# A change to a kernel

A Trainium2 kernel in raw Bass. Each change is traced through the code before it is run; then its result is given, and at the end why.

## The inputs

From the reference program:

~~~python
D_MODEL = 1024
BATCH = 1
SEQ = 256
DEPTH = 1
ROPE_THETA = 10000.0
NORM_EPS = 1e-6
Q_BLOCK = 128
MLA_HEADS = 8
MLA_NOPE_DIM = 64
MLA_ROPE_DIM = 32
MLA_QK_DIM = MLA_NOPE_DIM + MLA_ROPE_DIM
MLA_V_DIM = 64
MLA_Q_LORA = 768
MLA_KV_LORA = 256
MLA_WIDTH = MLA_HEADS * MLA_V_DIM
DIFF_HEADS = 4
DIFF_HEAD_DIM = 64
DIFF_V_DIM = 2 * DIFF_HEAD_DIM
DIFF_WIDTH = DIFF_HEADS * DIFF_V_DIM
N_BRANCHES = 2
IN_WIDTH = MLA_Q_LORA + MLA_KV_LORA + MLA_ROPE_DIM + 3 * DIFF_WIDTH + N_BRANCHES * D_MODEL
N_EXPERTS = 32
TOP_K = 4
D_EXPERT = D_MODEL
SWIGLU_ALPHA = 1.702
SWIGLU_LIMIT = 7.0
kernel_name = 'hybrid_mla_diffattn_gated_moe'
~~~

The reference program's inputs, by name, type and shape:

~~~text
x: float32 [1, 256, 1024]
attn_norm: float32 [1, 1024]
w_in: float32 [1, 1024, 4640]
mla_q_lat_norm: float32 [1, 768]
mla_kv_lat_norm: float32 [1, 256]
mla_w_uq: float32 [1, 768, 768]
mla_w_ukv: float32 [1, 256, 1024]
mla_q_norm: float32 [1, 96]
mla_k_norm: float32 [1, 96]
diff_q_norm: float32 [1, 64]
diff_k_norm: float32 [1, 64]
diff_lambda_q1: float32 [1, 64]
diff_lambda_k1: float32 [1, 64]
diff_lambda_q2: float32 [1, 64]
diff_lambda_k2: float32 [1, 64]
diff_subln: float32 [1, 128]
w_branch_mla: float32 [1, 512, 1024]
w_branch_diff: float32 [1, 512, 1024]
w_out: float32 [1, 1024, 1024]
ffn_norm: float32 [1, 1024]
w_router: float32 [1, 1024, 32]
b_router: float32 [1, 32]
w_mlp1: float32 [1, 32, 1024, 2048]
b_mlp1: float32 [1, 32, 2048]
w_mlp2: float32 [1, 32, 1024, 1024]
b_mlp2: float32 [1, 32, 1024]
~~~

## The kernel

This version passes the check below. Parts that the changes do not touch are left out, as marked.

~~~python
import math
from contextlib import ExitStack
import numpy as np
import concourse.bass as bass
from concourse import mybir
F32 = mybir.dt.float32
F32R = mybir.dt.float32r
I32 = mybir.dt.int32
ALU = mybir.AluOpType
ACT = mybir.ActivationFunctionType
AX = mybir.AxisListType
P = 128
SEQ, D = 256, 1024
NM = SEQ // P
KD = D // P
EPS = 1e-6
HA, NOPE, ROPE_A, VA = 8, 64, 32, 64
QK_A = NOPE + ROPE_A
Q_LORA, KV_LORA = 768, 256
KQ, KKV = Q_LORA // P, KV_LORA // P
HD, DD = 4, 64
SUB, DV = 2 * HD, 2 * DD
WA, WD = HA * VA, HD * DV
LAMBDA_INIT = 0.8 - 0.6 * math.exp(-0.3 * 0)
E, TOP_K, F = 32, 4, D
# ... lines 26 to 35 left out
HALF = 512
# ... lines 37 to 42 left out
ONCE = (3, 6)
# ... lines 44 to 49 left out
FAR = 1024.0
# ... lines 51 to 63 left out
HEAD = head_chunks()
NHEAD = len(HEAD)
# ... lines 66 to 68 left out
def slot_of(n):
    if n - NHEAD in ONCE:
        return WIDE + ONCE.index(n - NHEAD)
    return ring_place(n) % WIDE
def lap_of(n):
    return 1 if n - NHEAD in ONCE else ring_place(n) // WIDE + 1
# ... lines 75 to 81 stand in the diff
            return ctx.enter_context(nc.sbuf_tensor(name, [parts, cols], dt))
        sems = {}
        def sem(name):
            if name not in sems:
                sems[name] = ctx.enter_context(nc.semaphore(name))
            return sems[name]
# ... lines 88 to 93 left out
        tok_r = sb("tok_r", NM * D)
# ... lines 95 to 101 left out
        qkd_r, soft_r = late_r[:, 0:NM * 2 * WD], late_r[:, NM * 2 * WD:]
        v3 = lambda t, a: t.rearrange("p (a b) -> p a b", a=a)
        acc = v3(acc_r[:], NM)
# ... lines 105 to 112 left out
        dv, va = v3(v_r[:, 0:NM * WD], NM), v_r[:, NM * WD:].rearrange("p (m h d) -> p m h d", m=NM, h=HA)
        latT = v3(latT_r, KQ + KKV)
        o_raw = latT_r.rearrange("p (m h d) -> p m h d", m=NM, h=SUB)
        dqkT = v3(tok_r[:], SUB)
# ... lines 117 to 123 stand in the diff
        b1_sb, b2_sb = qkT_r[0:E, 0:2 * F], qkT_r[0:E, 2 * F:2 * F + D]
        hot_0 = 3 * D
        onehot = qkT_r[:, hot_0:hot_0 + NM * P].rearrange("p (m e s) -> p m e s", m=NM, e=2)
        gated = qkT_r[:, hot_0 + NM * P:hot_0 + 2 * NM * P].rearrange("p (m e s) -> p m e s", m=NM, e=2)
        gatedT = qkT_r[:, hot_0 + 2 * NM * P:hot_0 + 3 * NM * P]
        pick = qkT_r[0:E, hot_0 + 3 * NM * P:hot_0 + 3 * NM * P + P].rearrange("p (e s) -> p e s", e=2)
        xT = v3(feat_r[:, 0:KD * P], KD)
        glu, sig, lin, act_out = (v3(gate_r[:, i * D:(i + 1) * D], 2) for i in range(4))
        aT = [v3(soft_r[:, i * HALF:(i + 1) * HALF], 4) for i in range(2)]
        y_sb = soft_r[:, D:2 * D]
        fold = sb("fold", E)
# ... lines 135 to 141 stand in the diff
        eye32 = sb("eye32", COLS, parts=E)
        place, weight = sb("place", NM * COLS), sb("weight", NM * COLS)
        place_v, weight_v = v3(place[:], NM), v3(weight[:], NM)
        eps = sb("eps", 1)
        ssq = sb("ssq", 64)
        rstd = sb("rstd", 64)
# ... lines 148 to 150 left out
        logit_v = v3(logit[:], NM)
# ... lines 152 to 154 left out
        chosen, expd = sb("chosen", NM * E), sb("expd", NM * E)
        chosen_v, expd_v = v3(chosen[:], NM), v3(expd[:], NM)
        negtop, gsum, grec = sb("negtop", NM), sb("gsum", NM), sb("grec", NM)
# ... lines 158 to 161 left out
        bank = [ctx.enter_context(nc.psum_tensor(f"bank{i}", [P, HALF], F32)) for i in range(8)]
        landed = [sem(f"landed{s}") for s in range(WIDE + len(ONCE))]
        head_landed = [sem(f"head_landed{s}") for s in range(HEAD_RING)]
        ring_used = sem("ring_used")
# ... lines 166 to 184 left out
        def load_expert_chunk(eng, n, c, pair):
            eng.dma_start(slot(n), expert_w[pair, c]).then_inc(landed[slot_of(n)], 16)
        def gain(ap, n):
            return ap.rearrange("(a n) -> a n", a=1).broadcast_to([P, n])
        tab_v = tab.rearrange("p (m c) -> p m c", m=NM)
        def norm_rotate(eng, name, qk, m, n, width, r, gains, rot, tab0, tmp):
# ... lines 191 to 197 left out
            tt = eng.tensor_tensor
            tt(t4, t4, r.unsqueeze(2).broadcast_to([P, 2 * n, width]), ALU.mult).then_inc(sem(f"{name}_normed"), 1)
            eng.wait_ge(sem(f"{name}_normed"), m + 1)
            for i in range(2):
                g = gains[:, i * width:(i + 1) * width].unsqueeze(1).broadcast_to([P, n, width])
                tt(t4[:, i * n:(i + 1) * n], t4[:, i * n:(i + 1) * n], g, ALU.mult).then_inc(sem(f"{name}_scaled"), 1)
            eng.wait_ge(sem(f"{name}_scaled"), 2 * m + 2)
            for dst, x_, by in ((a, x1, cos), (b, x2, sin), (c, x2, cos), (d, x1, sin)):
                tt(dst, x_, by, ALU.mult).then_inc(sem(f"{name}_rotated"), 1)
# ... lines 207 to 211 left out
        def _(sp):
# ... lines 213 to 219 left out
                    sp.dma_start(rows_sb[:], rows).then_inc(sem("small_landed"), 16)
# ... lines 221 to 224 left out
            def load_pair(i, pair, cycle):
                for c in range(JOB_CHUNKS):
# ... lines 227 to 240 left out
                    elif place == 1:
                        sp.wait_ge(sem("qka_turned"), HA)
                        sp.wait_ge(sem("o_turned"), 4)
                    else:
                        sp.wait_ge(ring_used, min(NHEAD - HEAD_RING + 2 * (place - EXTRA + 1), NHEAD))
# ... lines 246 to 251 left out
            for i in range(2 * NM):
                m, c = i % 2, slice((i // 2) * HALF, (i // 2 + 1) * HALF)
                sp.wait_ge(sem("acc_added"), 4 * (PAIRS - 1) + i + 1)
                sp.dma_start(out[m * P:(m + 1) * P, c], acc[:, m, c]).then_inc(sem("stored"), 16)
# ... lines 256 to 258 left out
            with sp.Fori(1, ROUNDS) as r:
                with sp.If(most > r * SLOTS):
# ... lines 261 to 264 left out
                    for m in range(NM):
                        sp.dma_start(out[m * P:(m + 1) * P, :], acc[:, m]).then_inc(sem("stored"), 16)
# ... lines 267 to 269 left out
        def _(pool):
            pool.memset(ident[:], 0.0).then_inc(sem("const_set"), 1)
            pool.memset(before[:], 1.0).then_inc(sem("const_set"), 1)
            pool.memset(ones[:], 1.0).then_inc(sem("const_set"), 1)
            pool.memset(mask[:], 0.0).then_inc(sem("const_set"), 1)
            pool.memset(eye32[:], 0.0).then_inc(sem("const_set"), 1)
            pool.memset(eps[:], EPS).then_inc(sem("const_set"), 1)
            pool.memset(weight[:], 0.0).then_inc(sem("const_set"), 1)
            pool.memset(fold[:], 0.0).then_inc(sem("const_set"), 1)
# ... lines 279 to 281 left out
            for c in (0, 2 * P):
                pool.affine_select(out=mask[:, c:c + P], in_=mask[:, c:c + P], compare_op=ALU.is_ge, fill=-BIG,
                                   base=0, pattern=[[-1, P]], channel_multiplier=1).then_inc(sem("tables_ready"), 1)
            pool.affine_select(out=before[:], in_=before[:], compare_op=ALU.is_gt, fill=0.0, base=0,
                               pattern=[[1, P]], channel_multiplier=-1).then_inc(sem("tables_ready"), 1)
            pool.affine_select(out=eye32[:, 0:ROUNDS * E], in_=eye32[:, 0:ROUNDS * E], compare_op=ALU.not_equal,
                               fill=1.0, base=0, pattern=[[0, ROUNDS], [-1, E]], channel_multiplier=1)\
                .then_inc(sem("tables_ready"), 1)
            for q in range(4):
                pool.affine_select(out=fold[:], in_=fold[:], compare_op=ALU.not_equal, fill=1.0, base=-E * q,
                                   pattern=[[-1, E]], channel_multiplier=1).then_inc(sem("folded"), 1)
                pool.wait_ge(sem("folded"), q + 1)
            pool.iota(iota[:], pattern=[[1, SLOTS]], base=int(FAR), channel_multiplier=0,
                      allow_small_or_imprecise_dtypes=True).then_inc(sem("tables_ready"), 1)
# ... lines 296 to 299 left out
            for m in range(NM):
                r = rstd[:, 40 + HD * m:40 + HD * (m + 1)].unsqueeze(2).broadcast_to([P, HD, DV])
                pool.tensor_tensor(o_b[:, m], o_b[:, m], r, ALU.mult).then_inc(sem("ob_normed"), 1)
            pool.wait_ge(sem("sub_gain_scaled"), 1)
            for m in range(NM):
# ... lines 305 to 310 stand in the diff
                return pe.transpose(dst, src, ident[0:rows, 0:rows])
            def arrive(n):
                pe.wait_ge(head_landed[n % HEAD_RING], 16 * (n // HEAD_RING + 1))
            def split_part(banks, n, ks, ms=range(NM)):
                name, k0, nk, _, cols = HEAD[n]
                i = SPLIT.index(n)
                first = 4 if name == "w_ba" else 0
                kmax = KD if name in ("w_in", "w_out") else 4
                pe.wait_ge(sem("lo_ready"), 2 * i + (2 if ks[-1] == k0 + nk - 1 else 1))
                hi, lo = (v3(v, nk) for v in split_views(i))
                for m in ms:
                    for k in ks:
                        for left, right in ((0, hi), (0, lo), (1, hi)):
                            mm = pe.matmul(banks[m][:, 0:cols], featT[left][:, first + k, m * P:(m + 1) * P], right[:, k - k0, :],
                                           start=(k == 0 and left == 0 and right is hi),
# ... lines 326 to 331 stand in the diff
            pe.wait_ge(sem("ident_ready"), 1)
            for m in range(NM):
                pe.wait_ge(sem("xg_ready"), m + 1)
                for k in range(KD):
                    mm = turn(bank[2 * m + k // 4][:, (k % 4) * P:(k % 4 + 1) * P], xn[:, m, k * P:(k + 1) * P])
# ... lines 337 to 364 left out
            for i in range(KQ // 2):
# ... lines 366 to 372 left out
                mm.then_inc(ring_used, 1)
# ... lines 374 to 382 left out
            mm.then_inc(ring_used, 1)
# ... lines 384 to 438 left out
                mm.then_inc(sem("o_turned"), 1)
# ... lines 440 to 482 left out
            for m in range(NM):
# ... lines 484 to 486 left out
                mm.then_inc(sem("o_turned"), 1)
            split_product((bank[4], bank[5]), (chunk_index("w_bd", 0, HALF),))
            pe.wait_ge(sem("featT_ready"), 8)
            def turn_half(src, h, done, ready):
                for m in range(NM):
                    pe.wait_ge(ready, 2 * h + m + 1)
                    for i in range(4):
                        k = 4 * h + i
                        mm = turn(bank[4 + 2 * h + m][:, i * P:(i + 1) * P], src[:, m, k * P:(k + 1) * P])
                    mm.then_inc(done, 1)
            split_product((bank[0], bank[1]), (chunk_index("w_ba", 0, 0),))
            split_part((bank[2], bank[3]), chunk_index("w_ba", 0, HALF), range(HD), (0,))
            turn_half(merged, 0, sem("merged_turned"), sem("merged_ready"))
            split_part((bank[2], bank[3]), chunk_index("w_ba", 0, HALF), range(HD), (1,))
            n = chunk_index("w_out", 0, 0)
            pe.wait_ge(sem("featT_ready"), 10)
            split_part((bank[0], bank[1]), n, range(KD // 2), (0,))
            turn_half(merged, 1, sem("merged_turned"), sem("merged_ready"))
# ... lines 505 to 542 stand in the diff
                                   skip_group_check=True)
                mm.then_inc(sem("counts"), 1)
                for m in range(NM):
                    mm = turn(bank[2][0:E, SEQ + m * P:SEQ + (m + 1) * P], weight_v[:, m, 0:E])
                mm.then_inc(sem("weights_turned"), 1)
            def gather():
                for k in range(KD):
                    for m in range(NM):
                        mm = pe.matmul(bank[6 + k // 4][:, (k % 4) * P:(k % 4 + 1) * P], t_sb[:, m, k * P:(k + 1) * P],
                                       onehot[:, m].rearrange("p e s -> p (e s)"),
                                       start=(m == 0), stop=(m == 1), skip_group_check=True)
                    if k % 4 == 3:
                        mm.then_inc(sem("gathered"), 1)
# ... lines 556 to 567 left out
            def pair(i, cycle, first=False, second=False):
                j = 2 * cycle + i
                for f in range(2):
                    if not (first and f == 0):
                        if not first:
                            pe.wait_ge(sem("acc_added"), 4 * j - 2 + 2 * f)
                        start_u(f, j)
                    for k in range(KD):
                        if f == 0 and k % 4 == 0:
                            pe.wait_ge(sem("xT_copied"), 2 * j + k // 4 + 1)
# ... lines 578 to 587 stand in the diff
                            pe.wait_ge(sem("act_ready0"), j + 1)
                            turn_act(0)
                for k in range(KD):
                    if k % 4 == 0:
# ... lines 592 to 602 left out
                    if k % 2:
                        mm.then_inc(ring_used, 1)
# ... lines 605 to 613 left out
                    if k == 3:
                        pe.wait_ge(sem("aT_copied1"), j + 1)
                        pe.wait_ge(sem("onehot_ready"), j + 2)
# ... lines 617 to 621 left out
                for h in range(2):
                    pe.wait_ge(sem(f"y_copied{h}"), j + 1)
                    for m in range(NM):
                        if second:
                            pe.matmul(bank[2 * h + m][:], weightT[:, m * P:(m + 1) * P], b2_sb[:, h * HALF:(h + 1) * HALF],
# ... lines 627 to 635 stand in the diff
                pair(0, j)
                pair(1, j)
            most = pe.value_load(fullest_i[0:1, 0:1], min_val=0, max_val=SEQ)
            with pe.Fori(1, ROUNDS) as r:
# ... lines 640 to 644 left out
        def _(act):
            act.dma_start(g_attn, gain(attn_norm, D)).then_inc(sem("gain_landed"), 16)
# ... lines 647 to 652 left out
            def split_hi(i):
                n = SPLIT[i]
                act.wait_ge(head_landed[n % HEAD_RING], 16 * (n // HEAD_RING + 1))
                if i >= BUFFERS:
                    act.wait_ge(ring_used, SPLIT[i - BUFFERS] + 1)
                _, _, nk, _, cols = HEAD[n]
                act.copy(split_views(i)[0], head_slot(n, nk * cols)).then_inc(sem("hi_ready"), 1)
# ... lines 660 to 669 left out
            act.activation(ssq[:, 0:NM], ssq[:, 0:NM], ACT.Sqrt, bias=eps[:], scale=1.0 / D).then_inc(sem("x_rooted"), 1)
# ... lines 671 to 675 left out
            for u, c0 in enumerate((O_Q, O_Q + Q_LORA // 2, O_KV)):
                split_hi(2 * u + 3)
                act.wait_ge(ring_used, chunk_index("w_in", 4, c0) + 1)
# ... lines 679 to 691 left out
            act.activation(ssq[:, 4:6], ssq[:, 4:6], ACT.Sqrt, bias=eps[:], scale=1.0 / Q_LORA).then_inc(sem("lat_rooted"), 1)
            act.activation(ssq[:, 6:8], ssq[:, 6:8], ACT.Sqrt, bias=eps[:], scale=1.0 / KV_LORA).then_inc(sem("lat_rooted"), 1)
            split_hi(9)
            act.wait_ge(ring_used, chunk_index("w_in", 4, O_DQ) + 1)
# ... lines 696 to 737 left out
            for m in range(NM):
                if m:
                    act.wait_ge(sem("qka_summed"), m)
                act.activation(squares, qka[:, m].rearrange("p a b -> p (a b)"), ACT.Square).then_inc(sem("qka_squared"), 1)
            act.wait_ge(sem("qka_summed"), NM)
            for m in range(NM):
                act.activation(rstd[:, 16 * m + 8:16 * m + 24], ssq[:, 16 * m + 8:16 * m + 24], ACT.Sqrt, bias=eps[:],
                               scale=1.0 / QK_A).then_inc(sem("qka_rooted"), 1)
# ... lines 746 to 748 left out
            def oT_copy(i):
                act.wait_ge(sem("o_turned"), i + 1)
                act.wait_ge(ring_used, chunk_index("w_bd", 0, 0))
                k = 4 * (i // 2)
                act.copy(featT[0][:, k:k + 4, (i % 2) * P:(i % 2 + 1) * P], v3(bank[i][:], 4)).then_inc(sem("featT_hi"), 1)
            def exps(s):
# ... lines 755 to 757 left out
                for m in range(NM):
                    c = slice(0, P) if m == 0 else slice(P, 3 * P)
                    act.activation(probs[:, s % 2, c], scored[:, s % 2, c], ACT.Exp, bias=nmax[:, 2 * s + m:2 * s + m + 1],
                                   accum_out=sums[:, 2 * s + m:2 * s + m + 1]).then_inc(sem("exped"), 1)
            def probsT_copy(s):
# ... lines 763 to 765 left out
                act.copy(probsT[:, s % 2], bank[2 + s % 2][:, 0:3 * P]).then_inc(sem("probsT_copied"), 1)
            def gates_copy(s):
                if s % 4 == 3:
                    g = s // 4
                    act.wait_ge(ring_used, chunk_index("w_in", 4, O_GATE + g * HALF) + 1)
                    for m in range(NM):
                        act.activation(gates[:, m, g * HALF:(g + 1) * HALF], bank[6 + m][:], ACT.Copy,
                                       scale=rstd[:, m:m + 1]).then_inc(sem("gates_copied"), 1)
            act.wait_ge(sem("lat_ready"), 4)
            for lo, hi in ((0, SUB), (SUB, SUB + HA)):
                if lo:
                    for p_ in range(0, HA, 2):
                        i = QKA_ORDER[p_]
                        act.wait_ge(sem("qka_turned"), p_ + 1)
                        act.copy(qkaT[0:QK_A, 2 * i:2 * i + 2, :], v3(bank[p_][0:QK_A, :], 2)).then_inc(sem("qkaT_copied0"), 1)
                for s in range(lo, hi + 1):
                    if s < hi:
                        exps(s)
                    if s == 0:
                        act.wait_ge(ring_used, chunk_index("w_in", 4, O_DV) + 1)
# ... lines 786 to 795 left out
                    if s == SUB + 1:
                        for m in range(NM):
                            act.wait_ge(sem("ob_diffed"), m + 1)
                            act.activation(tok_r[:, m * WD:(m + 1) * WD], o_b[:, m].rearrange("p a b -> p (a b)"),
                                           ACT.Square).then_inc(sem("ob_squared"), 1)
                    if s == SUB + 3:
                        act.wait_ge(sem("ob_summed"), NM)
                        act.activation(ssq[:, 40:40 + 2 * HD], ssq[:, 40:40 + 2 * HD], ACT.Sqrt, bias=eps[:],
                                       scale=1.0 / DV).then_inc(sem("ob_rooted"), 1)
            act.wait_ge(sem("scores"), SUB + HA)
# ... lines 806 to 812 stand in the diff
                act.activation(gates[:, m], gates[:, m], ACT.Sigmoid).then_inc(sem("gates_ready"), 1)
            oT_copy(2)
            oT_copy(3)
# ... lines 816 to 824 left out
            load_expert_chunk(act, NHEAD + ONCE[0], ONCE[0], 0)
            split_hi(26)
            split_hi(27)
# ... lines 828 to 859 stand in the diff
            def pair(j, first=False):
                for f in range(2):
                    act.wait_ge(sem(f"glu_ready{f}"), j + 1)
                    act.activation(sig[:, f], glu[:, f], ACT.Sigmoid, scale=ALPHA).then_inc(sem(f"sig_ready{f}"), 1)
                    act.wait_ge(sem(f"act_turned{f}"), j + 1)
                    act.wait_ge(ring_used, JOB_CHUNKS * j + NHEAD)
                    act.copy(aT[f], v3(bank[6 + f][:], 4)).then_inc(sem(f"aT_copied{f}"), 1)
                act.wait_ge(sem("gated_turned"), j + 1)
                if not first:
                    act.wait_ge(sem("scattered"), 4 * j)
                else:
                    act.wait_ge(sem("weights_turned"), 1)
# ... lines 872 to 878 stand in the diff
            with act.Fori(1, PAIRS) as j:
                pair(j)
            act.wait_ge(sem("counted"), 1)
            most = act.value_load(fullest_i[0:1, 0:1], min_val=0, max_val=SEQ)
# ... lines 883 to 887 left out
        def _(dve):
            chain = [0]
            def link(ins):
                chain[0] += 1
                ins.then_inc(sem("dve_chain"), 1)
                dve.wait_ge(sem("dve_chain"), chain[0])
            tt, ts, stt = dve.tensor_tensor, dve.tensor_scalar, dve.scalar_tensor_tensor
            dve.memset(logit_v[:, :, E:], -SENTINEL).then_inc(sem("sentinels"), 1)
            dve.wait_ge(sem("gain_landed"), 16)
            for m in range(NM):
                dve.wait_ge(sem(f"x_landed{m}"), 16)
                tt(xn[:, m], acc[:, m], g_attn, ALU.mult).then_inc(sem("xg_ready"), 1)
            def split_lo(i, halves=(0, 1)):
# ... lines 901 to 904 left out
                for a in halves:
                    c = slice(a * nk * cols // 2, (a + 1) * nk * cols // 2)
                    tt(lo[:, c], head_slot(n, nk * cols)[:, c], hi[:, c], ALU.subtract).then_inc(sem("lo_ready"), 1)
            def turned_lo(i, k, m, b, before):
                dve.wait_ge(sem("featT_hi"), before + i + 1)
# ... lines 910 to 916 left out
            for i in range(1, 9):
                if i == 3:
                    dve.wait_ge(sem("x_rooted"), 1)
                    dve.reciprocal(rstd[:, 0:NM], ssq[:, 0:NM]).then_inc(sem("x_inverted"), 1)
                split_lo(i)
            dve.wait_ge(sem("small_landed"), 16)
            link(tt(scratch_m[:, 0:2 * DD], lam_in[:, 0:2 * DD], lam_in[:, 2 * DD:], ALU.mult))
            dve.tensor_reduce(lam[:, 0:2], v3(scratch_m[:, 0:2 * DD], 2), AX.X, ALU.add).then_inc(sem("lambda_summed"), 1)
# ... lines 925 to 927 left out
            for m in range(NM):
                stt(qlat[:, m], qlat[:, m], rstd[:, 4 + m:5 + m], g_qlat, ALU.mult, ALU.mult).then_inc(sem("lat_ready"), 1)
# ... lines 930 to 948 left out
            def scale_mask(s):
# ... lines 950 to 952 left out
                scale = DD ** -0.5 if s < SUB else QK_A ** -0.5
# ... lines 954 to 967 left out
            dve.wait_ge(sem("tables_ready"), TABLES)
            for s in range(SUB + 1):
# ... lines 970 to 977 left out
                if s < NM:
                    dve.wait_ge(sem("qka_rooted"), s + 1)
                    r = rstd[:, 8 + 16 * s:24 + 16 * s]
                    dve.reciprocal(r, r).then_inc(sem("qka_inverted"), 1)
            for p_ in range(1, HA, 2):
                i = QKA_ORDER[p_]
                dve.wait_ge(sem("qka_turned"), p_ + 1)
                dve.tensor_copy(qkaT[0:QK_A, 2 * i:2 * i + 2, :], v3(bank[p_][0:QK_A, :], 2)).then_inc(sem("qkaT_copied1"), 1)
# ... lines 986 to 988 left out
            ts(g_sub, g_sub, 1.0 - LAMBDA_INIT, None, ALU.mult).then_inc(sem("sub_gain_scaled"), 1)
            pairs = o_raw.rearrange("p m (h a) d -> p m h a d", a=2)
            def diff_piece(s):
# ... lines 992 to 997 left out
                elif s == SUB + 2:
                    for m in range(NM):
                        dve.wait_ge(sem("ob_squared"), m + 1)
                        dve.tensor_reduce(ssq[:, 40 + HD * m:40 + HD * (m + 1)], v3(tok_r[:, m * WD:(m + 1) * WD], HD),
                                          AX.X, ALU.add).then_inc(sem("ob_summed"), 1)
                elif s == SUB + 4:
                    dve.wait_ge(sem("ob_rooted"), 1)
                    dve.reciprocal(rstd[:, 40:48], ssq[:, 40:48]).then_inc(sem("ob_inverted"), 1)
# ... lines 1006 to 1016 left out
            def gate(name, h, g0, b0):
                dve.wait_ge(ring_used, chunk_index(name, 0, h * HALF) + 1)
                for m in range(NM):
                    g = gates[:, m, g0 + h * HALF:g0 + (h + 1) * HALF]
                    tt(g, bank[b0 + m][:], g, ALU.mult).then_inc(sem("branch_gated"), 1)
# ... lines 1022 to 1028 left out
            for h in range(2):
                gate("w_ba", h, 0, 2 * h)
                dve.wait_ge(sem("branch_gated"), 6 + 2 * h)
                for m in range(NM):
                    c = slice(h * HALF, (h + 1) * HALF)
                    tt(merged[:, m, c], gates[:, m, c], gates[:, m, D + c.start:D + c.stop], ALU.add)\
                        .then_inc(sem("merged_ready"), 1)
                if h == 1:
                    split_lo(25)
                for m in range(NM):
# ... lines 1039 to 1095 stand in the diff
                link(dve.tensor_reduce(gsum[:, m:m + 1], expd_v[:, m], AX.X, ALU.add))
                link(dve.reciprocal(grec[:, m:m + 1], gsum[:, m:m + 1]))
                ts(weight_v[:, m, 0:E], expd_v[:, m], grec[:, m:m + 1], None, ALU.mult).then_inc(sem("weights_ready"), 1)
            def onehots(j):
                for m in range(NM):
                    ins = tt(onehot[:, m], iota_b, spread(place_v[:, m, bass.ds(2 * j, 2)]), ALU.is_equal)
# ... lines 1102 to 1104 left out
            def pair(j, first=False):
                dve.wait_ge(sem("onehot_ready"), j + 1)
# ... lines 1107 to 1110 left out
                for m in range(NM):
                    ins = tt(gated[:, m], onehot[:, m], spread(weight_v[:, m, bass.ds(2 * j, 2)]), ALU.mult)
                ins.then_inc(sem("gated_ready"), 1)
                dve.wait_ge(sem("gathered"), 2 * j + 2)
                dve.wait_ge(sem("gated_ready"), j + 1)
                onehots(j + 1).then_inc(sem("onehot_ready"), 1)
                for f in range(2):
                    dve.wait_ge(ring_used, JOB_CHUNKS * j + NHEAD + KD // 2 * (f + 1))
                    if not first:
                        dve.wait_ge(sem(f"act_turned{f}"), j)
                    ts(glu[:, f], bank[2 * f][:], LIMIT, None, ALU.min).then_inc(sem(f"glu_ready{f}"), 1)
                    ts(lin[:, f], bank[2 * f + 1][:], LIMIT, -LIMIT, ALU.min, ALU.max).then_inc(sem(f"lin_ready{f}"), 1)
                    dve.wait_ge(sem(f"glu_ready{f}"), j + 1)
                    dve.wait_ge(sem(f"lin_ready{f}"), 2 * j + 1)
                    stt(lin[:, f], lin[:, f], 1.0, glu[:, f], ALU.add, ALU.mult).then_inc(sem(f"lin_ready{f}"), 1)
                    dve.wait_ge(sem(f"lin_ready{f}"), 2 * j + 2)
                    dve.wait_ge(sem(f"sig_ready{f}"), j + 1)
                    tt(act_out[:, f], lin[:, f], sig[:, f], ALU.mult).then_inc(sem(f"act_ready{f}"), 1)
                picks(j + 1).then_inc(sem("pick_ready"), 1)
                if first:
# ... lines 1131 to 1136 stand in the diff
                    h, m = i // 2, i % 2
                    dve.wait_ge(sem("scattered"), 4 * j + i + 1)
                    a = acc[:, m, h * HALF:(h + 1) * HALF]
                    tt(a, bank[i][:], a, ALU.add).then_inc(sem("acc_added"), 1)
            pair(0, first=True)
            dve.memset(place_v[:, :, ROUNDS * E:], 0.0).then_inc(sem("place_pad"), 1)
            for m in range(NM):
                for r in range(1, ROUNDS):
                    ts(place_v[:, m, r * E:(r + 1) * E], place_v[:, m, 0:E], -float(SLOTS * r), None, ALU.add)\
                        .then_inc(sem("placed"), 1)
                    dve.tensor_copy(weight_v[:, m, r * E:(r + 1) * E], weight_v[:, m, 0:E]).then_inc(sem("placed"), 1)
            dve.wait_ge(sem("placed"), NM + 2 * NM * (ROUNDS - 1))
# ... lines 1149 to 1153 left out
            with dve.Fori(1, ROUNDS) as r:
                with dve.If(most > r * SLOTS):
                    dve.wait_ge(sem("stored"), 16 * 2 * NM + 16 * NM * (r - 1))
                    dve.sem_inc(sem("rounds_begun"), 1)
                    with dve.Fori(0, PAIRS) as p_:
                        pair(r * PAIRS + p_)
# ... lines 1160 to 1166 stand in the diff
        inv = (1.0 / (np.float32(10000.0) ** (np.arange(0, dim, 2, dtype=np.float32) / np.float32(dim)))).astype(np.float32)
        ang = np.arange(SEQ, dtype=np.float32)[:, None] * inv[None, :]
        cols += [np.cos(ang).astype(np.float32), np.sin(ang).astype(np.float32)]
    tabs = np.concatenate(cols, axis=1)
    return np.ascontiguousarray(tabs.reshape(NM, P, -1).transpose(1, 0, 2).reshape(P, -1))
# ... lines 1172 to 1177 left out
def expert_weights(w1, w2):
    up = w1.reshape(PAIRS, 2, KD, P, 2, 2, HALF).transpose(0, 5, 2, 3, 1, 4, 6).reshape(PAIRS, 2 * KD, P, SLOT)
    down = w2.reshape(PAIRS, 2, KD, P, D).transpose(0, 2, 3, 1, 4).reshape(PAIRS, KD, P, SLOT)
    chunks = np.concatenate([up, down], axis=1)
    return chunks.reshape(PAIRS, JOB_CHUNKS, 2, P, SLOT).transpose(0, 1, 3, 2, 4).reshape(PAIRS, JOB_CHUNKS, P, DOUBLE)
def row_params(a):
# ... lines 1184 to 1196 stand in the diff
    laid["rows"] = row_params(a)
    arrays = {f"in_{name}": value for name, value in laid.items()}
    args = [nc.dram_tensor(f"in_{name}", value.shape, F32, kind="ExternalInput").ap() for name, value in laid.items()]
    out = nc.dram_tensor("out_h", [SEQ, D], F32, kind="ExternalOutput").ap()
    build(nc, *args, out)
    r = _run(nc, [arrays], core_ids=[0])
    return r.results[0]["out_h"].reshape(1, SEQ, D)
~~~

## The check

Each version is built for the chip and then run in the instruction-level simulator with its race detector on. The run must end, and the outputs must be finite and agree with the reference within bounds. A version can fail by a data race, a semaphore race, a deadlock, NaN or inf, wrong values, a read of memory that it has not written, or a refusal by the build. The simulator fills memory that was never written with NaN and refuses most reads of bytes that still belong to an earlier tile.

## Change 1, to the kernel above

~~~diff
--- before.py
+++ after.py
@@ -75,7 +75,7 @@
 HEAD_AT = [P * sum(nk * cols for _, _, nk, _, cols in HEAD[:n]) for n in range(NHEAD)]
 def chunk_index(matrix, k, c0):
     return next(n for n, (w, k0, nk, c, _) in enumerate(HEAD) if (w, c) == (matrix, c0) and k0 <= k < k0 + nk)
-def build(nc, x, attn_norm, q_lat_norm, kv_lat_norm, ffn_norm, b1, b2, head_w, expert_w, rows, out):
+def build(nc, x, attn_norm, q_lat_norm, kv_lat_norm, b1, b2, head_w, expert_w, rows, out):
     ctx = ExitStack()
     with ctx:
         def sb(name, cols, dt=F32, parts=P):
@@ -117,7 +117,6 @@
         qkaT = v3(qkT_r[:], 2 * HA)
         squares = qkT_r[:, 0:2 * HA * QK_A]
         o_b = qkd_r[:, 0:NM * WD].rearrange("p (m h d) -> p m h d", m=NM, h=HD)
-        g_ffn = soft_r[:, 0:D]
         merged, t_sb, tT = xn, xn, v3(feat_r[:], KD)
         soft = v3(soft_r, 6)
         scored, probs, probsT = soft[:, 0:2], soft[:, 2:4], soft[:, 4:6]
@@ -135,7 +134,7 @@
         partial = sb("partial", SEQ)
         rows_sb = sb("rows_sb", sum(ROW_PARTS))
         cuts = [sum(ROW_PARTS[:i]) for i in range(len(ROW_PARTS) + 1)]
-        tab, g_qkd, g_qka, lam_in, g_sub, b_rt, w_rt = (rows_sb[:, a:b] for a, b in zip(cuts, cuts[1:]))
+        tab, g_qkd, g_qka, lam_in, g_sub, b_rt, w_rt, g_ffn = (rows_sb[:, a:b] for a, b in zip(cuts, cuts[1:]))
         ident, before, ones = sb("ident", P), sb("before", P), sb("ones", P)
         mask = sb("mask", 3 * P)
         iota = sb("iota", SLOTS)
@@ -305,6 +304,9 @@
                 pool.wait_ge(sem("ob_normed"), m + 1)
                 pool.tensor_tensor(o_b[:, m], o_b[:, m], g_sub.unsqueeze(1).broadcast_to([P, HD, DV]), ALU.mult)\
                     .then_inc(sem("ob_ready"), 1)
+            pool.wait_ge(sem("small_landed"), 16)
+            pool.tensor_tensor(v3(w_rt, KD), v3(w_rt, KD), g_ffn.unsqueeze(2).broadcast_to([P, KD, E]), ALU.mult)\
+                .then_inc(sem("router_scaled"), 1)
         @block.tensor
         def _(pe):
             def turn(dst, src, rows=P):
@@ -326,6 +328,8 @@
                                            stop=(k == kmax - 1 and left == 1), skip_group_check=True)
                 if ks[-1] == k0 + nk - 1 and ms[-1] == NM - 1:
                     mm.then_inc(ring_used, 1)
+                elif ks[-1] == kmax - 1 and (name, HEAD[n][3]) == ("w_out", HALF):
+                    mm.then_inc(sem("h_first"), 1)
             def split_product(banks, chunks):
                 for n in chunks:
                     split_part(banks, n, range(HEAD[n][1], HEAD[n][1] + HEAD[n][2]))
@@ -505,38 +509,69 @@
             split_part((bank[0], bank[1]), n, range(KD // 2), (1,))
             pe.wait_ge(sem("featT_ready"), 12)
             split_product((bank[0], bank[1]), (n + 1,))
-            split_product((bank[2], bank[3]), (n + 2, n + 3))
-            def start_u(f, j):
+            wr = v3(w_rt, KD)
+            def h_turn(h, m):
+                pe.wait_ge(sem("h_ready"), 2 * h + m + 1)
+                for i in range(4):
+                    k = 4 * h + i
+                    mm = turn(bank[4 + 2 * h + m][:, i * P:(i + 1) * P], acc[:, m, k * P:(k + 1) * P])
+                mm.then_inc(sem("t_turned"), 1)
+            def part_logits(i, c):
+                for q in range(4):
+                    k = 4 * i + q
+                    mm = pe.matmul(bank[4][q * E:(q + 1) * E, c], wr[:, k, :], tT[:, k, c],
+                                   start=(i == 0), stop=(i == 1), skip_group_check=True)
+                return mm
+            def logits(m):
+                pe.wait_ge(sem("partial_copied"), m + 1)
+                pe.matmul(bank[5][:, m * E:(m + 1) * E], partial[:, m * P:(m + 1) * P], fold[:],
+                          start=True, stop=True, skip_group_check=True).then_inc(sem("logits"), 1)
+            def first_gather(m, ks):
+                for k in ks:
+                    mm = pe.matmul(bank[6 + k // 4][:, (k % 4) * P:(k % 4 + 1) * P], t_sb[:, m, k * P:(k + 1) * P],
+                                   onehot[:, m].rearrange("p e s -> p (e s)"),
+                                   start=(m == 0), stop=(m == 1), skip_group_check=True)
+                    if m == 1 and k % 4 == 3:
+                        mm.then_inc(sem("gathered"), 1)
+            split_part((bank[2], bank[3]), n + 2, range(KD // 2), (0,))
+            split_part((bank[2], bank[3]), n + 3, range(KD // 2, KD), (0,))
+            h_turn(0, 0)
+            h_turn(0, 1)
+            split_part((bank[2], bank[3]), n + 2, range(KD // 2), (1,))
+            h_turn(1, 0)
+            split_part((bank[2], bank[3]), n + 3, range(KD // 2, KD - 2), (1,))
+            pe.wait_ge(sem("router_scaled"), 1)
+            pe.wait_ge(sem("tT_copied"), 3)
+            part_logits(0, slice(0, SEQ))
+            part_logits(1, slice(0, P)).then_inc(sem("partials"), 1)
+            split_part((bank[2], bank[3]), n + 3, range(KD - 2, KD), (1,))
+            pe.wait_ge(sem("tables_ready"), TABLES)
+            logits(0)
+            h_turn(1, 1)
+            pe.wait_ge(sem("chosen"), 1)
+            pe.matmul(bank[2][:, 0:E], before[:], chosen_v[:, 0], start=True, stop=True, skip_group_check=True)\
+              .then_inc(sem("places"), 1)
+            pe.matmul(bank[2][:, E:2 * E], ones[:], chosen_v[:, 0], start=True, stop=False, skip_group_check=True)
+            pe.wait_ge(sem("tT_copied"), 4)
+            part_logits(1, slice(P, SEQ)).then_inc(sem("partials"), 1)
+            pe.wait_ge(sem("t_scaled"), 1)
+            pe.wait_ge(sem("first_onehot"), 1)
+            first_gather(0, (0, 1))
+            logits(1)
+            first_gather(0, range(2, 6))
+            pe.wait_ge(sem("chosen"), NM)
+            pe.matmul(bank[2][:, E:2 * E], before[:], chosen_v[:, 1], start=False, stop=True, skip_group_check=True)\
+              .then_inc(sem("places"), 1)
+            first_gather(0, range(6, KD))
+            pe.wait_ge(sem("t_scaled"), NM)
+            pe.wait_ge(sem("onehot_ready"), 1)
+            first_gather(1, range(KD))
+            def start_u(f, j, start=True):
                 pe.wait_ge(sem("pick_ready"), j + 1)
                 for g in range(2):
                     c0 = g * F + f * HALF
                     pe.matmul(bank[2 * f + g][:], pick.rearrange("p e s -> p (e s)"), b1_sb[:, c0:c0 + HALF],
-                              start=True, stop=False, skip_group_check=True)
-            for h in range(2):
-                turn_half(t_sb, h, sem("t_turned"), sem("hg_ready"))
-            pe.wait_ge(sem("small_landed"), 16)
-            wr = v3(w_rt, KD)
-            for i in range(2):
-                pe.wait_ge(sem("tT_copied"), 2 * (i + 1))
-                for q in range(4):
-                    k = 4 * i + q
-                    mm = pe.matmul(bank[0][q * E:(q + 1) * E, 0:SEQ], wr[:, k, :], tT[:, k, :],
-                                   start=(i == 0), stop=(i == 1), skip_group_check=True)
-            mm.then_inc(sem("partials"), 1)
-            pe.wait_ge(sem("partial_copied"), 1)
-            pe.wait_ge(sem("tables_ready"), TABLES)
-            for m in range(NM):
-                mm = pe.matmul(bank[1][:, m * E:(m + 1) * E], partial[:, m * P:(m + 1) * P], fold[:],
-                               start=True, stop=True, skip_group_check=True)
-            mm.then_inc(sem("logits"), 1)
-            pe.wait_ge(sem("logits_read"), NM)
-            pe.wait_ge(sem("bias_landed"), 32)
-            start_u(0, 0)
-            pe.wait_ge(sem("chosen"), NM)
-            pe.matmul(bank[2][:, 0:E], before[:], chosen_v[:, 0], start=True, stop=True, skip_group_check=True)
-            pe.matmul(bank[2][:, E:2 * E], ones[:], chosen_v[:, 0], start=True, stop=False, skip_group_check=True)
-            pe.matmul(bank[2][:, E:2 * E], before[:], chosen_v[:, 1], start=False, stop=True, skip_group_check=True)\
-              .then_inc(sem("places"), 1)
+                              start=start, stop=False, skip_group_check=True)
             def weights_turn():
                 for m in range(NM):
                     mm = pe.matmul(bank[3][:, 0:E], ones[:], chosen_v[:, m], start=(m == 0), stop=(m == 1),
@@ -578,10 +613,15 @@
                         if k % 2 == 0:
                             two = pair_arrive(i, cycle, (f * KD + k) // 2)
                         w = two.rearrange("p (k e g n) -> p k e g n", k=2, e=2, g=2)[:, k % 2]
+                        late = first and f == 0
                         for g, b in enumerate((bank[2 * f], bank[2 * f + 1])):
                             for e in range(2):
                                 mm = pe.matmul(b[e * SLOTS:(e + 1) * SLOTS, :], xT[:, k, e * SLOTS:(e + 1) * SLOTS],
-                                               w[:, e, g, :], start=False, stop=(k == KD - 1), skip_group_check=True)
+                                               w[:, e, g, :], start=(late and k == 0), stop=(k == KD - 1),
+                                               skip_group_check=True)
+                        if late and k == 3:
+                            pe.wait_ge(sem("bias_landed"), 32)
+                            start_u(0, j, False)
                         if k % 2:
                             mm.then_inc(ring_used, 1)
                         if f == 1 and k == 5:
@@ -627,9 +667,6 @@
                                       start=True, stop=False, skip_group_check=True)
                         pe.matmul(bank[2 * h + m][:], gatedT[:, m * P:(m + 1) * P], y_sb[:, h * HALF:(h + 1) * HALF],
                                   start=not second, stop=True, skip_group_check=True).then_inc(sem("scattered"), 1)
-            pe.wait_ge(sem("onehot_ready"), 1)
-            pe.wait_ge(sem("t_scaled"), 2)
-            gather()
             pair(0, 0, first=True)
             pair(1, 0, second=True)
             with pe.Fori(1, PAIRS // 2) as j:
@@ -806,7 +843,8 @@
             act.dma_start(b1_sb, b1).then_inc(sem("bias_landed"), 16)
             act.dma_start(b2_sb, b2).then_inc(sem("bias_landed"), 16)
             act.wait_ge(sem("valued"), SUB + HA)
-            act.dma_start(g_ffn, gain(ffn_norm, D)).then_inc(sem("ffn_gain_landed"), 16)
+            act.wait_ge(sem("o_turned"), 2)
+            load_expert_chunk(act, NHEAD + ONCE[1], ONCE[1], 0)
             split_hi(22)
             act.wait_ge(sem("gates_copied"), 8)
             for m in range(NM):
@@ -828,32 +866,39 @@
             def tT_copy(i):
                 h, m = i // 2, i % 2
                 act.wait_ge(sem("t_turned"), i + 1)
+                if i == 1:
+                    act.wait_ge(ring_used, chunk_index("w_out", 0, HALF) + 1)
+                if i == 3:
+                    act.wait_ge(ring_used, chunk_index("w_out", 4, HALF) + 1)
                 act.copy(tT[:, 4 * h:4 * h + 4, m * P:(m + 1) * P], v3(bank[4 + i][:], 4)).then_inc(sem("tT_copied"), 1)
-            for h in range(2):
-                if h:
-                    tT_copy(0)
-                    tT_copy(1)
-                for m in range(NM):
-                    act.wait_ge(sem("h_ready"), 2 * h + m + 1)
-                    if h:
-                        act.wait_ge(sem("h_squared"), m + 1)
-                    act.activation(soft_r[:, D + m * HALF:D + (m + 1) * HALF], acc[:, m, h * HALF:(h + 1) * HALF],
-                                   ACT.Square, accum_out=ssq[:, 50 + 2 * h + m:51 + 2 * h + m]).then_inc(sem("h_squared"), 1)
+            def h_square(h, m):
+                act.wait_ge(sem("h_ready"), 2 * h + m + 1)
+                if (h, m) != (0, 0):
+                    act.wait_ge(sem("h_squared"), 2 * h + m)
+                act.activation(tok_r[:, D:D + HALF], acc[:, m, h * HALF:(h + 1) * HALF],
+                               ACT.Square, accum_out=ssq[:, 50 + 2 * h + m:51 + 2 * h + m]).then_inc(sem("h_squared"), 1)
+            def h_root(m):
+                act.wait_ge(sem("h_squared"), 3 + m)
+                act.wait_ge(sem("h_biased"), 1)
+                act.activation(ssq[:, 54 + m:55 + m], ssq[:, 52 + m:53 + m], ACT.Sqrt, bias=ssq[:, 56 + m:57 + m],
+                               scale=1.0 / D).then_inc(sem("h_rooted"), 1)
+            def t_scale(m):
+                act.wait_ge(sem("h_inverted"), m + 1)
+                if m:
+                    act.wait_ge(sem("h_squared"), 4)
+                act.activation(t_sb[:, m], acc[:, m], ACT.Copy, scale=rstd[:, 54 + m:55 + m]).then_inc(sem("t_scaled"), 1)
+            h_square(0, 0)
+            h_square(0, 1)
+            h_square(1, 0)
+            h_root(0)
+            tT_copy(0)
+            tT_copy(1)
             tT_copy(2)
+            t_scale(0)
+            h_square(1, 1)
             tT_copy(3)
-            act.wait_ge(sem("h_summed"), 1)
-            act.activation(ssq[:, 54:56], ssq[:, 54:56], ACT.Sqrt, bias=eps[:], scale=1.0 / D).then_inc(sem("h_rooted"), 1)
-            act.wait_ge(sem("h_inverted"), 1)
-            for m in range(NM):
-                act.activation(t_sb[:, m], t_sb[:, m], ACT.Copy, scale=rstd[:, 54 + m:55 + m]).then_inc(sem("t_scaled"), 1)
-            act.wait_ge(sem("hg_ready"), 4)
-            act.wait_ge(sem("h_squared"), 4)
-            load_expert_chunk(act, NHEAD + ONCE[1], ONCE[1], 0)
-            def xT_copy(j):
-                for i in range(2):
-                    act.wait_ge(sem("gathered"), 2 * j + i + 1)
-                    act.copy(xT[:, 4 * i:4 * i + 4, :], v3(bank[6 + i][:], 4)).then_inc(sem("xT_copied"), 1)
-            xT_copy(0)
+            h_root(1)
+            t_scale(1)
             for m in range(NM):
                 act.wait_ge(sem("top_negated"), m + 1)
                 act.activation(expd_v[:, m], logit_v[:, m, 0:E], ACT.Exp, bias=negtop[:, m:m + 1]).then_inc(sem("router_exped"), 1)
@@ -872,7 +917,6 @@
                 act.copy(gatedT, bank[2][:, 0:SEQ]).then_inc(sem("gatedT_copied"), 1)
                 if first:
                     act.copy(weightT[:], bank[2][0:E, SEQ:]).then_inc(sem("weightT_copied"), 1)
-                xT_copy(j + 1)
                 act.wait_ge(sem("y_half"), j + 1)
                 act.copy(y_sb[:, 0:HALF], bank[4][:]).then_inc(sem("y_copied0"), 1)
             pair(0, first=True)
@@ -1039,57 +1083,69 @@
                     turned_lo(2 * h + m, 4 * h, m, 4 + 2 * h + m, 8)
             split_lo(26)
             split_lo(27)
-            dve.wait_ge(sem("ffn_gain_landed"), 16)
             dve.wait_ge(sem("merged_turned"), 4)
-            for h in range(2):
-                dve.wait_ge(ring_used, chunk_index("w_out", 4, h * HALF) + 1)
+            def h_add(h, m):
                 c = slice(h * HALF, (h + 1) * HALF)
-                for m in range(NM):
-                    tt(acc[:, m, c], bank[2 * h + m][:], acc[:, m, c], ALU.add).then_inc(sem("h_ready"), 1)
-                for m in range(NM):
-                    dve.wait_ge(sem("h_ready"), 2 * h + m + 1)
-                    tt(t_sb[:, m, c], acc[:, m, c], g_ffn[:, c], ALU.mult).then_inc(sem("hg_ready"), 1)
-            dve.wait_ge(sem("h_squared"), 4)
-            tt(ssq[:, 54:56], ssq[:, 50:52], ssq[:, 52:54], ALU.add).then_inc(sem("h_summed"), 1)
-            dve.wait_ge(sem("partials"), 1)
-            dve.tensor_copy(partial[:], bank[0][:, 0:SEQ]).then_inc(sem("partial_copied"), 1)
-            dve.wait_ge(sem("h_rooted"), 1)
-            dve.reciprocal(rstd[:, 54:56], ssq[:, 54:56]).then_inc(sem("h_inverted"), 1)
-            dve.wait_ge(sem("h_inverted"), 1)
+                tt(acc[:, m, c], bank[2 * h + m][:], acc[:, m, c], ALU.add).then_inc(sem("h_ready"), 1)
+            dve.wait_ge(ring_used, chunk_index("w_out", 4, 0) + 1)
+            h_add(0, 0)
+            h_add(0, 1)
             dve.wait_ge(sem("scores"), SUB + HA)
             dve.tensor_copy(pick, eye32[:, 0:2].unsqueeze(2).broadcast_to([E, 2, SLOTS])).then_inc(sem("pick_ready"), 1)
-            dve.wait_ge(sem("logits"), 1)
-            dve.wait_ge(sem("sentinels"), 1)
+            dve.wait_ge(sem("h_squared"), 2)
+            ts(ssq[:, 56:58], ssq[:, 50:52], 1.0 / D, EPS, ALU.mult, ALU.add).then_inc(sem("h_biased"), 1)
+            dve.wait_ge(sem("h_first"), 1)
+            h_add(1, 0)
+            def h_invert(m):
+                dve.wait_ge(sem("h_rooted"), m + 1)
+                dve.reciprocal(rstd[:, 54 + m:55 + m], ssq[:, 54 + m:55 + m]).then_inc(sem("h_inverted"), 1)
+            def partial_copy(m):
+                dve.wait_ge(sem("partials"), m + 1)
+                dve.tensor_copy(partial[:, m * P:(m + 1) * P], bank[4][:, m * P:(m + 1) * P])\
+                   .then_inc(sem("partial_copied"), 1)
             t8 = [top[:, 8 * m:8 * m + 8] for m in range(NM)]
-            for m in range(NM):
-                stt(logit_v[:, m, 0:E], bank[1][:, m * E:(m + 1) * E], rstd[:, 54 + m:55 + m], b_rt,
+            def choose(m):
+                dve.wait_ge(sem("logits"), m + 1)
+                dve.wait_ge(sem("sentinels"), 1)
+                dve.wait_ge(sem("h_inverted"), m + 1)
+                stt(logit_v[:, m, 0:E], bank[5][:, m * E:(m + 1) * E], rstd[:, 54 + m:55 + m], b_rt,
                     ALU.mult, ALU.add).then_inc(sem("logits_read"), 1)
-            for m in range(NM):
                 dve.wait_ge(sem("logits_read"), m + 1)
                 dve.max(t8[m], logit_v[:, m]).then_inc(sem("topped"), 1)
-            for m in range(NM):
                 dve.wait_ge(sem("topped"), m + 1)
-                ts(negtop[:, m:m + 1], t8[m][:, 0:1], -1.0, None, ALU.mult).then_inc(sem("top_negated"), 1)
-            for m in range(NM):
-                dve.wait_ge(sem("top_negated"), m + 1)
                 dve.memset(t8[m][:, TOP_K:8], -SENTINEL).then_inc(sem("top_cut"), 1)
-            for m in range(NM):
                 dve.wait_ge(sem("top_cut"), m + 1)
                 dve.match_replace(marked_v[:, m], t8[m], logit_v[:, m], SENTINEL).then_inc(sem("matched"), 1)
-            for m in range(NM):
                 dve.wait_ge(sem("matched"), m + 1)
                 ts(chosen_v[:, m], marked_v[:, m, 0:E], SENTINEL, None, ALU.is_ge).then_inc(sem("chosen"), 1)
+                ts(negtop[:, m:m + 1], t8[m][:, 0:1], -1.0, None, ALU.mult).then_inc(sem("top_negated"), 1)
             iota_b = iota[:].unsqueeze(1).broadcast_to([P, 2, SLOTS])
             def spread(ap, parts=P):
                 return ap.unsqueeze(2).broadcast_to([parts, 2, SLOTS])
-            dve.wait_ge(sem("places"), 1)
-            for m in range(NM):
+            def first_onehot(m):
+                dve.wait_ge(sem("places"), m + 1)
+                dve.wait_ge(sem("chosen"), m + 1)
                 stt(place_v[:, m, 0:E], bank[2][:, m * E:(m + 1) * E], FAR, chosen_v[:, m], ALU.add, ALU.mult)\
                     .then_inc(sem("placed"), 1)
-            for m in range(NM):
                 dve.wait_ge(sem("placed"), m + 1)
-                ins = tt(onehot[:, m], iota_b, spread(place_v[:, m, 0:2]), ALU.is_equal)
-            ins.then_inc(sem("onehot_ready"), 1)
+                tt(onehot[:, m], iota_b, spread(place_v[:, m, 0:2]), ALU.is_equal)\
+                    .then_inc(sem("onehot_ready" if m else "first_onehot"), 1)
+            def xT_copy(j):
+                for i in range(2):
+                    dve.wait_ge(sem("gathered"), 2 * j + i + 1)
+                    tt(xT[:, 4 * i:4 * i + 4, :], v3(bank[6 + i][:], 4),
+                       g_ffn[:, 4 * i:4 * i + 4].unsqueeze(2).broadcast_to([P, 4, P]), ALU.mult).then_inc(sem("xT_copied"), 1)
+            h_invert(0)
+            partial_copy(0)
+            dve.wait_ge(ring_used, chunk_index("w_out", 4, HALF) + 1)
+            h_add(1, 1)
+            choose(0)
+            first_onehot(0)
+            partial_copy(1)
+            h_invert(1)
+            choose(1)
+            first_onehot(1)
+            xT_copy(0)
             for m in range(NM):
                 dve.wait_ge(sem("router_exped"), m + 1)
                 link(tt(expd_v[:, m], expd_v[:, m], chosen_v[:, m], ALU.mult))
@@ -1131,6 +1187,7 @@
                     dve.wait_ge(sem("counts"), 1)
                     link(dve.tensor_reduce(fullest[:, 0:1], bank[3][:, 0:E], AX.X, ALU.max))
                     dve.tensor_copy(fullest_i[:], fullest[:, 0:1]).then_inc(sem("counted"), 1)
+                xT_copy(j + 1)
                 dve.wait_ge(ring_used, JOB_CHUNKS * j + NHEAD + JOB_CHUNKS)
                 dve.tensor_copy(y_sb[:, HALF:], bank[5][:]).then_inc(sem("y_copied1"), 1)
                 for i in range(2 * NM):
@@ -1160,7 +1217,7 @@
                     dve.wait_ge(sem("acc_added"), 4 * PAIRS * (r + 1))
                     dve.sem_inc(sem("rounds_added"), 1)
 TABLES = 5
-ROW_PARTS = (NM * (ROPE_A + DD), 2 * DD, 2 * QK_A, 4 * DD, DV, E, KD * E)
+ROW_PARTS = (NM * (ROPE_A + DD), 2 * DD, 2 * QK_A, 4 * DD, DV, E, KD * E, KD)
 def rope_tables():
     cols = []
     for dim in (ROPE_A, DD):
@@ -1184,13 +1241,14 @@
     rows = np.concatenate([a["diff_q_norm"], a["diff_k_norm"], a["mla_q_norm"], a["mla_k_norm"], a["diff_lambda_q1"],
                            a["diff_lambda_q2"], a["diff_lambda_k1"], a["diff_lambda_k2"], a["diff_subln"], a["b_router"]])
     w_rt = a["w_router"].reshape(KD, P, E).transpose(1, 0, 2).reshape(P, KD * E)
-    return np.ascontiguousarray(np.concatenate([rope_tables(), np.broadcast_to(rows, (P, rows.size)), w_rt], axis=1))
+    g_ffn = a["ffn_norm"].reshape(KD, P).T
+    return np.ascontiguousarray(np.concatenate([rope_tables(), np.broadcast_to(rows, (P, rows.size)), w_rt, g_ffn], axis=1))
 def kernel(**inputs):
     import concourse.bacc as _bacc
     from concourse.bass_utils import run_bass_kernel_spmd as _run
     nc = _bacc.Bacc("TRN2", target_bir_lowering=False, num_devices=1, dynamic_dma_scratch_size=1024)
     a = {name: np.ascontiguousarray(value)[0] for name, value in inputs.items()}
-    laid = {name: a[name] for name in ("x", "attn_norm", "mla_q_lat_norm", "mla_kv_lat_norm", "ffn_norm", "b_mlp1", "b_mlp2")}
+    laid = {name: a[name] for name in ("x", "attn_norm", "mla_q_lat_norm", "mla_kv_lat_norm", "b_mlp1", "b_mlp2")}
     laid["head_w"] = head_weights({"w_in": a["w_in"], "w_uq": a["mla_w_uq"], "w_ukv": a["mla_w_ukv"],
                                    "w_bd": a["w_branch_diff"], "w_ba": a["w_branch_mla"], "w_out": a["w_out"]})
     laid["expert_w"] = expert_weights(a["w_mlp1"], a["w_mlp2"])
~~~

### Trace

1. Hunks in order. `build` loses `ffn_norm`. `g_ffn` moves from `soft_r[:, 0:D]` to eight columns of `rows_sb`. Pool multiplies `w_rt` by it (`router_scaled`). `split_part` gains `h_first`. PE: the w_out HALF product is cut by m, raw h is turned into banks 4-7, partial logits go to bank 4, logits to bank 5, places to bank 2, and a new `first_gather` goes to banks 6 and 7. `start_u(0)` now follows k=3. The first `gather()` call is removed. ACT: chunk ONCE[1] is loaded earlier, the squares go to `tok_r[:, D:D+HALF]`, roots and scales are per m, and `xT_copy` leaves. DVE: adds, choice and onehots are per m, and `xT_copy` arrives with the gain. Host: `ROW_PARTS` and `row_params` gain KD columns.

2. Does the gain keep its meaning? `a["ffn_norm"].reshape(KD, P).T` puts feature k·128+p at [p,k]. `w_rt` has the same p and k. Logits become sum(h·g·w)·rstd + b, and `t_sb` = h·rstd is multiplied by g in `xT_copy`. Both match the norm. Pool waits `small_landed` 16 and PE waits `router_scaled` 1, so the scaled weights are ready.

3. Do the `split_part` counts hold? Chunk n+2 has k 0..3 and n+3 has k 4..7. With ms (0,), ks ending at 3 fires nothing, and ks ending at 7 fires `h_first`. Then n+2 with ms (1,) fires `ring_used`; ks 4,5 fire nothing and need only `lo_ready` 2i+1; ks 6,7 fire `ring_used`. The increments stay in chunk order. `BUFFERS` is left out; if it is at least 2, `split_hi(27)` waits on a chunk that is already consumed.

4. Does the handshake deadlock? DVE adds (0,0) and (0,1), giving `h_ready` 2; PE turns them; ACT squares twice; DVE sets `h_biased`; `h_first` frees h_add(1,0), giving `h_ready` 3. ACT squares (1,0), roots, and copies turns 0 and 1 (the latter needs n+2, which PE runs before h_turn(1,0)) and then 2. PE forms partials 1 and finishes n+3. DVE inverts, copies the partial, adds (1,1), then chooses after `logits(0)`. PE issues `logits(0)` before h_turn(1,1), which needs `h_ready` 4. `tT_copied` 4 gives partials 2, then the second choice. Each wait has an earlier producer; no cycle appears.

5. Are the scratch and statistics safe? `ssq` 50..53 hold the sums, 56..57 the first half divided by D plus EPS, and 54..55 the roots. `h_root(m)` waits `h_squared` 3+m and `h_biased`. Squares share one scratch, serialised by `h_squared` 2h+m. If `xn` lies in `tok_r` (its definition is left out), the scratch is `t_sb[:, 1, 0:512]`: `merged_turned` 4 precedes `h_ready`, and t_scale(1) waits `h_squared` 4, so both uses are ordered.

6. Can `tT` overwrite `featT` while n+3 still reads it? tT_copy(1) waits for n+2's `ring_used`, tT_copy(3) for n+3's. Copies 0 and 2 touch only m=0 columns, whose products PE issued before the turns. TensorE matmuls complete in program order, by the Trainium skill's TensorE page, so those reads are over.

7. The early chunk load waits `valued` SUB+HA and `o_turned` 2. The address of slot WIDE+1 is left out. The softmax buffers are finished at that count; nothing printed contradicts the move.

8. Bank 4: `partial_copy(0)` finishes before PE passes `partial_copied` 1, which precedes `part_logits(1, slice(P, SEQ))`. The four q outputs of `part_logits` start at partitions 0, 32, 64 and 96, so their starts clear different quadrants, and each is accumulated once with start False. Bank 5: `logits(1)` needs `partial_copied` 2, which DVE gives after it has read bank 5 for m=0.

9. Bank 2: the first `before` matmul increments `places`, and the `ones` matmul to `bank[2][:, E:2*E]` follows at once. DVE may read `bank[2][:, 0:E]` from `places` 1 on. Nothing orders that read with the `ones` write. The columns differ but bank and quadrants are the same, which the Trainium skill's PSUM page calls a collision if simultaneous. In time the short matmul follows directly, while DVE must still pass its semaphore and `chosen` waits; whether the check flags it by bank depends on its granularity. It stays a possible fault. The accumulation itself is sound: one start on E:2E, then start False, with no start between.

10. Now the gather. The removed form ran, per k, m=0 with start and m=1 at once without. The new one is `first_gather(0, (0, 1))`, `first_gather(0, range(2, 6))`, `first_gather(0, range(6, KD))`, then `first_gather(1, range(KD))`, with `start=(m == 0)`. All outputs cover 128 partitions; bank 6 holds k 0..3 at columns 0, 128, 256 and 384, bank 7 holds k 4..7. Do four open groups in one bank survive?

11. Run bank 6. k=0, m=0, start: bits cleared over 2 KiB, set on columns 0:128. k=1 start: all bits cleared, including 0:128, set on 128:256. k=2 leaves only 256:384, and k=3 only 384:512. No data is lost yet. Then m=1, start False: k=0 finds clear bits and overwrites the m=0 sum; k=1 and k=2 do the same; k=3 finds set bits and adds. The Trainium skill's PSUM page states this: a second start clears the first group's bits, and the next matmul without start overwrites with no error. `skip_group_check=True` silences the group check.

12. Bank 7 repeats it: k=4, 5 and 6 lose m=0, and only k=7 is right. `xT_copy(0)` then multiplies these banks into xT. Every slot of experts 0 and 1 filled by a token of rows 0..127 gets the onehot of m=1, normally zero there or another slot's token, so six of eight feature blocks are missing. Values are finite, since every column was written.

13. The late bias on banks 0 and 1: start at k=0 for e=0 covers partitions 0..63 and for e=1 covers 64..127, different quadrants. `start_u(0, j, False)` adds on set bits after `bias_landed` 32. That part is right.

14. Do later pairs repair it? They use `gather()`, which keeps m inside k. The scatter of pair 0 adds the wrong expert outputs into `acc`, and nothing recomputes them. With TOP_K 4 of 32, about 32 token-expert results of the first 128 rows are expected to be damaged, far beyond rounding.

15. Weighing: the cleared bits in `first_gather` spoil the result on every schedule. The bank 2 overlap of step 9 is earlier but only possible, and its byte ranges are disjoint. No deadlock, NaN or illegal operand was found. The forecast is finite wrong values, with a bank race as the lesser alternative.

Verdict before the run: it gives wrong values (chance of passing: 4 in 100).

### Result

The version failed with a data race.

~~~text
PsumBankConflict: PSUM bank conflict (core 0): DVE READ(bank2) and the earlier PE WRITE(bank2) both use PSUM bank 2, partitions 0-31, and nothing orders them: the earlier instruction is PE instruction #971 and engine DVE is only synchronized with PE instructions through #970.
Prior Instruction I-1857 :  PE Matmult out=[dt.float32@bank2_set+32:[[512, 128], [1, 32]]] in=[dt.float32@chosen_set:[[64, 128], [1, 32]], dt.float32@ones_set:[[128, 128], [1, 128]]] start_tensor_calc=True stop_tensor_calc=False tile_size=(128, 128) tile_position=(0, 0) 
Current Instruction I-3864 : DVE TensorScalarPtr wait:S[chosen]>=1 out=[dt.float32@place_set:[[260, 128], [1, 32]]] in=[dt.float32@bank2_set:[[512, 128], [1, 32]], 1024, dt.float32@chosen_set:[[64, 128], [1, 32]]] op0=AluOpType.add reverse0=False op1=AluOpType.mult reverse1=False apply_transpose=False is_tensor_scalar_addr=False is_scalar_tensor_tensor=True is_tensor_tensor_scan=False negate_second_output=False  update:S[placed]++1
~~~

## Trying a fix

Step 9 found this: `places` rises on PE #970, the `before` product, and nothing orders DVE's read of bank 2 after #971, the `ones` product, which writes the same bank. The increment belongs on #971. Steps 10 to 12 name a second fault, repeated starts in `first_gather`, mended too.

~~~diff
--- before.py
+++ after.py
@@ -531,5 +531,5 @@
                     mm = pe.matmul(bank[6 + k // 4][:, (k % 4) * P:(k % 4 + 1) * P], t_sb[:, m, k * P:(k + 1) * P],
                                    onehot[:, m].rearrange("p e s -> p (e s)"),
-                                   start=(m == 0), stop=(m == 1), skip_group_check=True)
+                                   start=(m == 0 and k % 4 == 0), stop=(m == 1), skip_group_check=True)
                     if m == 1 and k % 4 == 3:
                         mm.then_inc(sem("gathered"), 1)
@@ -550,7 +550,7 @@
             h_turn(1, 1)
             pe.wait_ge(sem("chosen"), 1)
-            pe.matmul(bank[2][:, 0:E], before[:], chosen_v[:, 0], start=True, stop=True, skip_group_check=True)\
+            pe.matmul(bank[2][:, 0:E], before[:], chosen_v[:, 0], start=True, stop=True, skip_group_check=True)
+            pe.matmul(bank[2][:, E:2 * E], ones[:], chosen_v[:, 0], start=True, stop=False, skip_group_check=True)\
               .then_inc(sem("places"), 1)
-            pe.matmul(bank[2][:, E:2 * E], ones[:], chosen_v[:, 0], start=True, stop=False, skip_group_check=True)
             pe.wait_ge(sem("tT_copied"), 4)
             part_logits(1, slice(P, SEQ)).then_inc(sem("partials"), 1)
~~~

`places` 1 now covers both products, and the next write of bank 2 waits for `chosen` 2, which DVE gives after its read. The count of `places` stays two. In `first_gather` only k=0 and k=4 clear their banks; the other m=0 products find clear bits and overwrite, and every m=1 product adds. The main risk is an ordering fault in the left-out lines, above all the address of the early expert chunk. Chance of passing: 82 in 100.

The patched version passed the check.

The run confirms that the two edits together give a version that passes; neither was tested alone, and the patched version was not run on a chip. The moved increment cures the bank conflict. DVE's first read of `places` results now waits for the `ones` product too. The new `start` cures the lost sums, a fault that no message had shown.

## Why change 1 failed

The rule that decides the case is in the message and on the Trainium skill's PSUM page: two engines are kept apart by bank and 32-partition quadrant, not by columns. Before the change, `places` came only after all three matmuls, so the same read of bank 2 was covered. The later `before` matmul was never at risk: it waits for `chosen` 2, which DVE gives after the first read.

The second rule, from the same page, is that a matmul with start clears the written bits of its whole bank in the quadrants it writes. Several column groups open in one bank and quadrant can therefore have at most one start, on the first matmul issued there. The old gather finished both m for one k before the next start, so it was safe.

A chip is at risk too: the PSUM page measures collisions at disjoint columns, with wrong reads and an error, if the accesses coincide. Whether they would coincide here was not run.

The trace in hindsight. Step 9 found the exact pair, then set it aside: "whether the check flags it by bank depends on its granularity". That was left open although the check runs with its race detector on, and the PSUM page guards by bank and quadrant. The argument that the short matmul "follows directly" is timing, not order, and a detector that asks for ordering needs no overlap in time.

Step 15 repeats the error in "only possible, and its byte ranges are disjoint", and ranks the fault of steps 10 to 12 first, though the bank 2 read comes before any use of the gathered data.

That second fault follows from the code and the PSUM page, and steps 10 and 11 hold. Step 12 errs only in "or another slot's token": the `ones` product counts the choices of rows 0..127 into the places of m=1, so the onehot of m=1 is zero in every slot that those rows fill. Its effect was never seen in a run: the conflict stopped the failing version, and the patched version has one start per bank.

To carry over. When a semaphore increment moves from the last of several matmuls into one PSUM bank to an earlier one, check every later matmul into that bank and quadrant against the reader, whatever columns it writes; a short time gap is no ordering.
